# Program-order issue of the sync-queue loads in the opening section (x, adaLN weights, first conv projections)

A Trainium2 kernel in Tile, reviewed for correctness before it was run.

## The reference

~~~python
import jax, jax.numpy as jnp
from jax import lax
import numpy as np
D_MODEL = 1024
BATCH = 1
SEQ = 512
DEPTH = 1
N_RET_HEADS = 8
RET_HEAD_DIM = D_MODEL // N_RET_HEADS
RET_WIDTH = N_RET_HEADS * RET_HEAD_DIM
RET_CHUNK = 128
ROPE_BASE = 10000.0
CONV_WIDTH = D_MODEL
CONV_GROUPS = 8
CONV_K = 3
FFN_HIDDEN = -(-8 * D_MODEL // (3 * 256)) * 256
EPS = 1e-6
N_MOD = 6
IN_SPLITS = [RET_WIDTH, RET_WIDTH, RET_WIDTH, RET_WIDTH,
             CONV_WIDTH, CONV_WIDTH, CONV_WIDTH,
             D_MODEL, D_MODEL]
IN_COLS = sum(IN_SPLITS)
kernel_name = "hybrid_retention_shortconv_block"
def rmsnorm(x, g):
    xf = x.astype(jnp.float32)
    y = xf * lax.rsqrt(jnp.mean(xf * xf, axis=-1, keepdims=True) + EPS)
    return (y * g.astype(jnp.float32)).astype(x.dtype)
def head_layernorm(y):
    yf = y.astype(jnp.float32)
    mu = jnp.mean(yf, axis=-1, keepdims=True)
    var = jnp.mean((yf - mu) ** 2, axis=-1, keepdims=True)
    return ((yf - mu) * lax.rsqrt(var + EPS)).astype(y.dtype)
def modulate(h, shift, scale):
    return h * (1.0 + scale[:, None, :]) + shift[:, None, :]
def rope(t, cos, sin):
    t1, t2 = jnp.split(t, 2, axis=-1)
    out = jnp.concatenate([t1 * cos - t2 * sin, t1 * sin + t2 * cos], axis=-1)
    return out.astype(t.dtype)
def retention_chunkwise(q, k, v, log_gamma):
    B, S, H, d = q.shape
    N = S // RET_CHUNK
    def to_chunks(t):
        return t.reshape(B, N, RET_CHUNK, H, t.shape[-1]).transpose(0, 3, 1, 2, 4)
    qc, kc, vc = to_chunks(q), to_chunks(k), to_chunks(v)
    idx = jnp.arange(RET_CHUNK, dtype=jnp.float32)
    rel = idx[:, None] - idx[None, :]
    lg = log_gamma[:, None, None]
    dmask = jnp.where(rel >= 0, jnp.exp(lg * jnp.maximum(rel, 0.0)), 0.0)
    scores = jnp.einsum('bhncd,bhnmd->bhncm', qc, kc) * dmask[None, :, None]
    inner = jnp.einsum('bhncm,bhnme->bhnce', scores, vc)
    zeta = jnp.exp(log_gamma[:, None] * (RET_CHUNK - 1 - idx)[None, :])
    kv = jnp.einsum('bhncd,bhnce->bhnde', kc * zeta[None, :, None, :, None], vc)
    chunk_decay = jnp.exp(log_gamma * RET_CHUNK)[None, :, None, None]
    def step(R, kv_n):
        return R * chunk_decay + kv_n, R
    _, R_prev = lax.scan(step, jnp.zeros_like(kv[:, :, 0]), kv.transpose(2, 0, 1, 3, 4))
    R_prev = R_prev.transpose(1, 2, 0, 3, 4)
    xi = jnp.exp(log_gamma[:, None] * (idx + 1.0)[None, :])
    cross = jnp.einsum('bhncd,bhnde->bhnce', qc, R_prev) * xi[None, :, None, :, None]
    out = inner + cross
    return out.transpose(0, 2, 3, 1, 4).reshape(B, S, H, vc.shape[-1])
def setup_inputs(seed: int = 0) -> dict:
    key = jax.random.key(seed)
    ks = jax.random.split(key, 20)
    D = D_MODEL
    nrm = lambda k, shape, fan_in, s=1.0: s * jax.random.normal(k, shape, jnp.float32) * fan_in ** -0.5
    x = jax.random.normal(ks[0], (BATCH, SEQ, D), jnp.float32)
    c = jax.random.normal(ks[1], (BATCH, D), jnp.float32)
    positions = jnp.broadcast_to(jnp.arange(SEQ, dtype=jnp.int32)[None, :], (BATCH, SEQ))
    return {
        "x": x,
        "c": c,
        "positions": positions,
        "ada_w": nrm(ks[2], (DEPTH, D, N_MOD * D), D, 0.1),
        "ada_b": 0.02 * jax.random.normal(ks[3], (DEPTH, N_MOD * D), jnp.float32),
        "norm_mix_g": 1.0 + 0.02 * jax.random.normal(ks[4], (DEPTH, D), jnp.float32),
        "w_in": nrm(ks[5], (DEPTH, D, IN_COLS), D),
        "conv_w": nrm(ks[6], (DEPTH, CONV_K, CONV_WIDTH), CONV_K),
        "ret_w_out": nrm(ks[7], (DEPTH, RET_WIDTH, D), RET_WIDTH),
        "conv_w_out": nrm(ks[8], (DEPTH, CONV_WIDTH, D), CONV_WIDTH),
        "mix_w_out": nrm(ks[9], (DEPTH, D, D), D),
        "norm_ffn_g": 1.0 + 0.02 * jax.random.normal(ks[10], (DEPTH, D), jnp.float32),
        "ffn_w_gate": nrm(ks[11], (DEPTH, D, FFN_HIDDEN), D),
        "ffn_w_up": nrm(ks[12], (DEPTH, D, FFN_HIDDEN), D),
        "ffn_w_down": nrm(ks[13], (DEPTH, FFN_HIDDEN, D), FFN_HIDDEN),
        "final_norm_g": 1.0 + 0.02 * jax.random.normal(ks[14], (D,), jnp.float32),
    }
def reference(x, c, positions, ada_w, ada_b, norm_mix_g, w_in, conv_w, ret_w_out,
              conv_w_out, mix_w_out, norm_ffn_g, ffn_w_gate, ffn_w_up, ffn_w_down,
              final_norm_g):
    B, S, D = x.shape
    H, d = N_RET_HEADS, RET_HEAD_DIM
    log_gamma = jnp.log(1.0 - 2.0 ** (-5.0 - jnp.arange(H, dtype=jnp.float32)))
    inv_freq = 1.0 / (ROPE_BASE ** (jnp.arange(0, d, 2, dtype=jnp.float32) / d))
    ang = positions.astype(jnp.float32)[..., None] * inv_freq
    cos, sin = jnp.cos(ang)[:, :, None, :], jnp.sin(ang)[:, :, None, :]
    split_pts = list(np.cumsum(IN_SPLITS)[:-1])
    cs = jax.nn.silu(c)
    for l in range(DEPTH):
        mod = cs @ ada_w[l] + ada_b[l]
        sh_m, sc_m, gt_m, sh_f, sc_f, gt_f = jnp.split(mod, N_MOD, axis=-1)
        h = modulate(rmsnorm(x, norm_mix_g[l]), sh_m, sc_m)
        proj = h @ w_in[l]
        q, k, v, g_ret, b_cv, c_cv, u_cv, g_a, g_b = jnp.split(proj, split_pts, axis=-1)
        q = rope(q.reshape(B, S, H, d), cos, sin)
        k = rope(k.reshape(B, S, H, d), cos, sin) * (d ** -0.5)
        v = v.reshape(B, S, H, d)
        y_ret = head_layernorm(retention_chunkwise(q, k, v, log_gamma)).reshape(B, S, RET_WIDTH)
        y_a = (jax.nn.silu(g_ret) * y_ret) @ ret_w_out[l]
        u = c_cv * u_cv
        u_pad = jnp.pad(u, ((0, 0), (CONV_K - 1, 0), (0, 0)))
        w = conv_w[l]
        conv = u_pad[:, 0:S] * w[0]
        for tap in range(1, CONV_K):
            conv = conv + u_pad[:, tap:tap + S] * w[tap]
        y_b = (b_cv * conv) @ conv_w_out[l]
        merged = jax.nn.sigmoid(g_a) * y_a + jax.nn.sigmoid(g_b) * y_b
        x = x + gt_m[:, None, :] * (merged @ mix_w_out[l])
        h = modulate(rmsnorm(x, norm_ffn_g[l]), sh_f, sc_f)
        f = (jax.nn.silu(h @ ffn_w_gate[l]) * (h @ ffn_w_up[l])) @ ffn_w_down[l]
        x = x + gt_f[:, None, :] * f
    return rmsnorm(x, final_norm_g)
_drawn_inputs = setup_inputs
def setup_inputs(seed=0):
    import zlib
    import numpy as np
    out = dict(_drawn_inputs(seed))
    spreads = {}
    factors = {'ada_b': 3.287,
     'norm_mix_g': 8.0,
     'ret_w_out': 2.746,
     'norm_ffn_g': 64.0,
     'final_norm_g': 8.292}
    for name, (base, spread) in spreads.items():
        noise = np.random.default_rng([zlib.crc32(name.encode()), seed]).standard_normal(out[name].shape)
        drawn = base * np.exp(spread * noise) if base else spread * noise
        out[name] = __import__('jax').numpy.asarray(drawn.astype(out[name].dtype))
    for name, factor in factors.items():
        out[name] = (out[name] * factor).astype(out[name].dtype)
    return out
~~~

## The kernel before

This version passed the check below.

~~~python
import math
from contextlib import ExitStack
import numpy as np
import concourse.bass as bass
import concourse.tile as tile
from concourse import mybir
from concourse.masks import make_identity
from concourse._compat import with_exitstack
F32 = mybir.dt.float32
F32R = mybir.dt.float32r
BF16 = mybir.dt.bfloat16
I32 = mybir.dt.int32
AF = mybir.ActivationFunctionType
ALU = mybir.AluOpType
AX = mybir.AxisListType
P = 128
S = 512
D = 1024
H = 8
KT = D // P
NT = S // P
FFN = 2816
NF = FFN // P
EPS = 1e-6
TWOPI = 2.0 * math.pi
MAGIC = 1.5 * 2.0**23
HALF = 0.4999999
COL = {n: i * D for i, n in enumerate(("q", "k", "v", "g", "b", "c", "u", "ga", "gb"))}
ADA = {n: i * D for i, n in enumerate(("sh_m", "sc_m", "gt_m", "sh_f", "sc_f", "gt_f"))}
def inv_two_pi_parts():
    from fractions import Fraction
    rest = Fraction("0.15915494309189533576888376337251436203445964574045644874766734405889679763")
    parts = []
    for _ in range(5):
        m, e = math.frexp(float(rest))
        p = math.ldexp(round(m * 4096), e - 12)
        parts.append(p)
        rest -= Fraction(p)
    return parts
class InTurn:
    def __init__(self, tc, engine):
        self.tc, self.engine, self.strict, self.last = tc, engine, False, None
    def __getattr__(self, name):
        op = getattr(self.engine, name)
        def run(*args, **kw):
            if self.strict and self.last is not None:
                with self.tc.issue_after(self.last.ins):
                    self.last = op(*args, **kw)
            else:
                self.last = op(*args, **kw)
            return self.last
        return run
@with_exitstack
def block_kernel(ctx, tc, x, c, positions, ada_w, ada_b, norm_mix_g, w_in, conv_w, ret_w_out,
                 conv_w_out, mix_w_out, norm_ffn_g, ffn_w_gate, ffn_w_up, ffn_w_down,
                 final_norm_g, inv_freq, decay, out):
    nc = tc.nc
    pe, vec, act, pool = (InTurn(tc, e) for e in (nc.tensor, nc.vector, nc.scalar, nc.gpsimd))
    mm, transpose = pe.matmul, pe.transpose
    cp = ctx.enter_context(tc.tile_pool(name="cp", bufs=1))
    hp = ctx.enter_context(tc.tile_pool(name="hp", bufs=1))
    wp = ctx.enter_context(tc.tile_pool(name="wp", bufs=4))
    tp = ctx.enter_context(tc.tile_pool(name="tp", bufs=32))
    sp = ctx.enter_context(tc.tile_pool(name="sp", bufs=4))
    ps = ctx.enter_context(tc.tile_pool(name="ps", bufs=4, space=bass.MemoryType.PSUM))
    def slot(name, dt=F32, shape=None):
        return tp.tile(shape or [P, S], dt, tag="slot", name=name)
    def scr(name, dt=F32, shape=None):
        return tp.tile(shape or [P, S], dt, tag="scr", bufs=12, name=name)
    def misc(name, dt=F32):
        return tp.tile([P, S], dt, tag="misc", bufs=6, name=name)
    def acc(name):
        return ps.tile([P, S], F32, tag="acc", bufs=4, name=name)
    def aux(name, shape=None):
        return ps.tile(shape or [P, S], F32, tag="aux", bufs=2, name=name)
    def pv(name):
        return ps.tile([P, S], F32, tag="pv", bufs=2, name=name)
    def load_raw(src, k0, nk, n0, nn, name):
        t = wp.tile([P, nk, nn], F32, tag="raw", bufs=3, name=name)
        with tc.issue_after(load_raw.last.ins):
            load_raw.last = nc.sync.dma_start(
                t, src[k0 * P:(k0 + nk) * P, n0:n0 + nn].rearrange("(k p) n -> p k n", p=P))
        return t
    def split(view, shape, name, eng=None):
        hi = wp.tile(shape, F32R, tag="hi", name=name + "_h")
        act.copy(hi, view)
        lo = wp.tile(shape, F32R, tag="lo", name=name + "_l")
        (eng or vec).tensor_tensor(lo, view, hi.bitcast(F32), ALU.subtract)
        return hi, lo
    def split_act(src, name, hi=None, lo=None, eng=None):
        hi = slot(name + "_h", F32R) if hi is None else hi
        lo = slot(name + "_l", F32R) if lo is None else lo
        act.copy(hi, src)
        (eng or vec).tensor_tensor(lo, src, hi.bitcast(F32), ALU.subtract)
        return hi, lo
    def mm3(o, wh, wl, xh, xl, first, last):
        mm(o, lhsT=wl, rhs=xh, start=first, stop=False)
        mm(o, lhsT=wh, rhs=xl, start=False, stop=False)
        mm(o, lhsT=wh, rhs=xh, start=False, stop=last)
    HS = S // 2
    c_sb = cp.tile([P, KT], F32, name="c_sb")
    nc.sync.dma_start(c_sb, c.rearrange("o (p k) -> (o p) k", p=P))
    rows = cp.tile([P, P], F32, name="rows")
    vec.memset(rows, 0.0)
    R_ADA, R_GM, R_GF, R_CW = 0, 48, 56, 64
    small = nc.gpsimd
    pool.strict = True
    eps_t = cp.tile([P, 1], F32, name="eps_t")
    pool.memset(eps_t, EPS)
    ident = cp.tile([P, P], F32, name="ident")
    make_identity(nc, ident)
    ones32 = cp.tile([P, P], F32, name="ones32")
    pool.memset(ones32, 1.0)
    pool.strict = False
    blk = cp.tile([P, P], F32, name="blk")
    posi = cp.tile([P, HS], I32, name="posi")
    ivf = cp.tile([P, 1], F32, name="ivf")
    with tc.issue_after(pool.last.ins):
        small.dma_start(rows[0:48], ada_b.rearrange("o (r p) -> (o r) p", p=P))
        small.dma_start(rows[48:56], norm_mix_g.rearrange("o (r p) -> (o r) p", p=P))
        small.dma_start(rows[56:64], norm_ffn_g.rearrange("o (r p) -> (o r) p", p=P))
        small.dma_start(rows[64:88], conv_w.rearrange("o t (r p) -> (o t r) p", p=P))
        for i in range(2):
            small.dma_start(posi[64 * i:64 * i + 64],
                            positions[0, HS * i:HS * (i + 1)].partition_broadcast(64))
        small.dma_start(ivf, inv_freq.rearrange("(f o) -> f o", o=1))
        pool.memset(blk, 0.0)
        pool.memset(blk[0:64, 0:64], 1.0)
        pool.memset(blk[64:128, 64:128], 1.0)
    x2 = x[0].rearrange("(t p) (h n) -> t h p n", p=P, n=S)
    cs = cp.tile([P, KT], F32, name="cs")
    act.activation(cs, c_sb, AF.Silu)
    warm = cp.tile([P, 1], F32, name="warm")
    with tc.issue_after(act.last.ins):
        act.activation(warm, eps_t, AF.Sqrt)
    blkr = cp.tile([P, P], F32R, name="blkr")
    onesr = cp.tile([P, P], F32R, name="onesr")
    vecs = []
    def rows_by_feature():
        tr = aux("tr_rows")
        transpose(tr[:, 0:P], rows, ident)
        vecs.append(cp.tile([P, P], F32, name="vecs"))
        act.copy(vecs[0], tr[:, 0:P])
    aw = ada_w[0].rearrange("(p k) n -> p k n", p=P)
    aw6 = ada_w[0].rearrange("(p k) (s n) -> p k s n", p=P, n=D)
    def ada_sum(pieces, n, name, a=None, k0=0):
        first = a is None
        if first:
            a = sp.tile([P, n], F32, tag="adaacc", bufs=2, name=f"acc_{name}")
        for k, piece in enumerate(pieces, k0):
            m = n // len(piece)
            for i, w in enumerate(piece):
                o = a[:, i * m:(i + 1) * m]
                if first and k == k0:
                    vec.tensor_scalar_mul(o, w, cs[:, k:k + 1])
                else:
                    vec.scalar_tensor_tensor(o, w, cs[:, k:k + 1], o, ALU.mult, ALU.add)
        return a
    mod = {}
    for f in ("m", "f"):
        mod["a_" + f] = cp.tile([P, KT], F32, name="a_" + f)
        mod["s_" + f] = cp.tile([P, KT], F32, name="s_" + f)
    ada_raw = {}
    def ada_load(f, j, n):
        s0 = 0 if f == "m" else 3
        cols = slice(j * P, (j + n) * P)
        pieces = []
        if n == 1:
            raw = wp.tile([P, KT, 2, P], F32, tag="raw", bufs=3, name=f"ada_{f}{j}")
            for k in range(0, KT, 4):
                for i in range(2):
                    load_raw.last = nc.sync.dma_start(raw[:, k:k + 4, i],
                                                      aw6[:, k:k + 4, s0 + i, cols])
            pieces = [[raw[:, k].rearrange("p s n -> p (s n)")] for k in range(KT)]
        else:
            for k in range(0, KT, 4):
                raw = wp.tile([P, 4, 2, n * P], F32, tag="raw", bufs=3, name=f"ada_{f}{j}_{k}")
                for q, i in ((q, i) for q in range(0, 4, 2) for i in range(2)):
                    load_raw.last = nc.sync.dma_start(raw[:, q:q + 2, i],
                                                      aw6[:, k + q:k + q + 2, s0 + i, cols])
                pieces += [[raw[:, q].rearrange("p s n -> p (s n)")] for q in range(4)]
        ada_raw[f, j] = pieces
    def mod_first(pt, pieces, k0):
        for k in range(k0, k0 + 4):
            for i in range(2):
                mm(pt[:, i:i + 1], lhsT=pieces[k][0][:, i * P:(i + 1) * P], rhs=cs[:, k:k + 1],
                   start=k == 0 and i == 0, stop=k == KT - 1 and i == 1)
    def mod_vecs(f, j, n, a=None, pt=None):
        if pt is None:
            pt = aux(f"mod_{f}{j}")
            a = ada_sum(ada_raw.pop((f, j)), 2 * n * P, f"{f}{j}") if a is None else a
            for i in range(2 * n):
                mm(pt[:, i:i + 1], lhsT=a[:, i * P:(i + 1) * P], rhs=ones32[:, 0:1],
                   start=True, stop=True)
        r0 = R_ADA + ADA["sc_" + f] // P + j
        r1 = R_ADA + ADA["sh_" + f] // P + j
        g0 = (R_GM if f == "m" else R_GF) + j
        av = mod["a_" + f][:, j:j + n]
        vec.tensor_tensor(av, pt[:, n:2 * n], vecs[0][:, r0:r0 + n], ALU.add)
        vec.scalar_tensor_tensor(av, av, 1.0, vecs[0][:, g0:g0 + n], ALU.add, ALU.mult)
        vec.tensor_tensor(mod["s_" + f][:, j:j + n], pt[:, 0:n], vecs[0][:, r1:r1 + n], ALU.add)
    def half_ss(part, s, h, name):
        junk = sp.tile([P, S], BF16, tag="junk", bufs=2, name=f"{name}_j{h}")
        act.activation(junk[:, 0:part.shape[-1]], part, AF.Square, accum_out=s[:, h:h + 1])
    def row_rstd(s, name):
        r = sp.tile([P, 1], F32, tag="rr", name=name + "_r")
        vec.tensor_tensor(r, s[:, 0:1], s[:, 1:2], ALU.add)
        act.activation(r, r, AF.Sqrt, scale=1.0 / D, bias=eps_t)
        vec.reciprocal(r, r)
        return r
    ang, angh, ah = misc("ang"), misc("angh", F32R), misc("ah")
    fr, fy, ft = misc("fr"), misc("fy"), misc("ft")
    ivp = inv_two_pi_parts()
    def to_frac(o, a, scale, n):
        yield vec.tensor_scalar(fy[:, 0:n], a, scale, MAGIC, ALU.mult, ALU.add)
        yield vec.tensor_scalar(fy[:, 0:n], fy[:, 0:n], 1.0, -MAGIC, ALU.mult, ALU.add)
        if scale != 1.0:
            yield vec.tensor_scalar(o, a, scale, 0.0, ALU.mult, ALU.add)
            a = o
        yield vec.tensor_tensor(o, a, fy[:, 0:n], ALU.subtract)
    def add_scaled(o, a, scale):
        return vec.scalar_tensor_tensor(o, a, scale, o, ALU.mult, ALU.add)
    def rotary_steps():
        yield vec.tensor_copy(ang[:, 0:HS], posi)
        yield vec.tensor_scalar(ang[:, 0:HS], ang[:, 0:HS], ivf, None, ALU.mult)
        yield vec.tensor_copy(angh[:, 0:HS], ang[:, 0:HS])
        yield vec.tensor_copy(ah[:, 0:HS], angh[:, 0:HS].bitcast(F32))
        yield vec.tensor_tensor(ah[:, HS:S], ang[:, 0:HS], ah[:, 0:HS], ALU.subtract)
        f = fr[:, 0:HS]
        yield from to_frac(fr, ah, ivp[0], S)
        yield from to_frac(fr, fr, 1.0, S)
        yield from to_frac(ft, ah, ivp[1], S)
        yield vec.tensor_tensor(fr, fr, ft, ALU.add)
        yield from to_frac(ft[:, 0:HS], ah[:, 0:HS], ivp[2], HS)
        yield vec.tensor_tensor(f, f, ft[:, 0:HS], ALU.add)
        yield vec.tensor_tensor(f, f, fr[:, HS:S], ALU.add)
        yield add_scaled(f, ah[:, HS:S], ivp[2])
        yield add_scaled(f, ah[:, 0:HS], ivp[3])
        yield add_scaled(f, ah[:, HS:S], ivp[3])
        yield add_scaled(f, ah[:, 0:HS], ivp[4])
        yield from to_frac(f, f, 1.0, HS)
        yield vec.tensor_scalar(fr[:, HS:S], f, 1.0, 0.25, ALU.mult, ALU.add)
        yield from to_frac(fr[:, HS:S], fr[:, HS:S], 1.0, HS)
        yield vec.tensor_scalar(fr, fr, HALF, -HALF, ALU.min, ALU.max)
    rot = rotary_steps()
    def rotary(n):
        for _, _ in zip(range(n), rot):
            pass
    wi = w_in[0]
    xs = [[None] * 2 for _ in range(NT)]
    w_raw = {}
    def x_load():
        for t in range(NT):
            xt = wp.tile([P, 2, S], F32, tag="hi", name=f"x_{t}")
            xs[t] = [xt[:, h] for h in range(2)] + [xt.rearrange("p h n -> p (h n)")]
            load_raw.last = nc.sync.dma_start(xs[t][2], x[0, t * P:(t + 1) * P, :])
    def w_load(k):
        for n in "cub":
            w_raw[n, k] = scr(f"w_{n}0_{k}", F32, [P, 2, 2 * P])
            load_raw.last = nc.sync.dma_start(
                w_raw[n, k], wi[k * P:(k + 2) * P, COL[n]:COL[n] + 2 * P].rearrange(
                    "(k p) n -> p k n", p=P))
    pe.strict = pool.strict = act.strict = vec.strict = True
    def busy(n):
        pt = aux("busy")
        for _ in range(n):
            mm(pt[:, 0:P], lhsT=ident, rhs=ident, start=True, stop=True)
    Hh = hp.tile([P, KT, S], F32R, tag="Hh", name="Hh")
    Hl = hp.tile([P, KT, S], F32R, tag="Hl", name="Hl")
    xT = [wp.tile([P, 2, S], F32, tag="lo", name=f"xT_{k}") for k in range(0, KT, 2)]
    ssq = sp.tile([P, NT], F32, tag="ssq", bufs=1, name="ssq")
    r4 = sp.tile([P, NT], F32, tag="r4", bufs=1, name="r4")
    txs = {}
    def x_squares(t):
        junk = scr(f"n1_{t}", BF16, [P, D])
        if t == 1:
            vec.scalar_tensor_tensor(junk, xs[t][2], 1.0, xs[t][2], ALU.mult, ALU.mult,
                                     accum_out=ssq[:, t:t + 1])
        else:
            act.activation(junk, xs[t][2], AF.Square, accum_out=ssq[:, t:t + 1])
        act.activation(r4[:, t:t + 1], ssq[:, t:t + 1], AF.Sqrt, scale=1.0 / D, bias=eps_t)
    def x_scaled(t):
        r = r4[:, t:t + 1]
        vec.reciprocal(r, r)
        vec.tensor_scalar_mul(xs[t][2], xs[t][2], r)
        for h in range(2):
            txs[t, h] = (pv if t == 2 else acc)(f"tx_{t}{h}").rearrange("p (k n) -> p k n", n=P)
            for k in range(4):
                transpose(txs[t, h][:, k], xs[t][h][:, k * P:(k + 1) * P], ident)
    def x_by_feature(t):
        for h in range(2):
            for q in range(2):
                o = xT[2 * h + q][:, :, t * P:(t + 1) * P]
                i = txs[t, h][:, 2 * q:2 * q + 2]
                if h:
                    vec.tensor_copy(o, i)
                else:
                    act.copy(o, i)
    x_load()
    ada_load("m", 0, 1)
    w_load(0)
    ada_load("m", 1, 1)
    ada_load("m", 2, 2)
    w_load(2)
    busy(16)
    x_squares(0)
    x_squares(1)
    x_scaled(0)
    x_scaled(1)
    x_squares(2)
    x_by_feature(0)
    x_scaled(2)
    x_squares(3)
    rows_by_feature()
    x_by_feature(1)
    mod0 = aux("mod_m0")
    pieces = ada_raw.pop(("m", 0))
    mod_first(mod0, pieces, 0)
    x_scaled(3)
    x_by_feature(2)
    x_by_feature(3)
    mod_first(mod0, pieces, 4)
    mod_vecs("m", 0, 1, pt=mod0)
    busy(8)
    grp = [(n, i) for n in "cub" for i in range(2)]
    gps = {}
    for i, g in enumerate(grp):
        gps[g] = acc(f"p_{g[0]}0{g[1]}") if i < 4 else pv(f"p_{g[0]}0{g[1]}")
    wt, raws = {}, {}
    hist = []
    hlast = []
    def w_hi(n, k):
        raws[n, k] = w_raw.pop((n, k))
        wt[n, k] = [slot(f"w_{n}0_{k}_{z}", F32R, [P, 2, 2 * P]) for z in "hl"]
        act.copy(wt[n, k][0], raws[n, k])
    def w_lo(n, k):
        hi, lo = wt[n, k]
        vec.tensor_tensor(lo, raws.pop((n, k)), hi.bitcast(F32), ALU.subtract)
    h32 = {}
    def h_hi(k):
        h32[k] = xT[k // 2][:, k % 2]
        av, sv = mod["a_m"][:, k:k + 1], mod["s_m"][:, k:k + 1]
        act.activation(h32[k], h32[k], AF.Identity, scale=av, bias=sv)
        hist.append(act.copy(Hh[:, k, :], h32[k]))
    def h_lo(k):
        hlast.append(vec.tensor_tensor(Hl[:, k, :], h32.pop(k), Hh[:, k, :].bitcast(F32),
                                       ALU.subtract))
    sums = {}
    def some_sums(j, n, k0, k1):
        if j < KT:
            part = ada_raw["m", j][k0:k1]
            sums[j] = ada_sum(part, 2 * n * P, f"m{j}", sums.get(j), k0)
    def products(k):
        ops = []
        for part in range(3):
            at = k == 0 and part == 0, k == KT - 1 and part == 2
            x = (Hl if part == 2 else Hh)[:, k, :]
            for n, i in grp:
                w = wt[n, k - k % 2][1 if part == 0 else 0][:, k % 2, :]
                ops.append((gps[n, i], w[:, i * P:(i + 1) * P], x, at, (n, i)))
        if k == KT - 1:
            ops.sort(key=lambda o: grp.index(o[4]))
        for o, w, x, (first, last), _ in ops:
            yield mm(o, lhsT=w, rhs=x, start=first, stop=last)
    def run(steps, n):
        for _, _ in zip(range(n), steps):
            pass
    w_hi("c", 0)
    w_hi("u", 0)
    w_lo("c", 0)
    h_hi(0)
    w_lo("u", 0)
    w_hi("b", 0)
    w_lo("b", 0)
    h_lo(0)
    act.copy(blkr, blk)
    act.copy(onesr, ones32)
    steps = products(0)
    run(steps, 12)
    some_sums(1, 1, 0, KT)
    mod_vecs("m", 1, 1, sums[1])
    h_hi(1)
    run(steps, 6)
    some_sums(2, 2, 0, 2)
    h_lo(1)
    for j in range(2, KT, 2):
        if j + 2 < KT:
            ada_load("m", j + 2, 2)
            w_load(j + 2)
        steps = products(j - 1)
        run(steps, 8)
        some_sums(j, 2, 4 if j > 2 else 2, KT)
        for n in "cub":
            w_hi(n, j)
        w_lo("c", j)
        w_lo("u", j)
        mod_vecs("m", j, 2, sums[j])
        w_lo("b", j)
        h_hi(j)
        run(steps, 10)
        some_sums(j + 2, 2, 0, 2)
        h_lo(j)
        run(products(j), 18)
        h_hi(j + 1)
        some_sums(j + 2, 2, 2, 4)
        h_lo(j + 1)
    run(products(KT - 1), 18)
    pe.strict = pool.strict = act.strict = vec.strict = False
    gate_w = {}
    def gate_split(p, i):
        if i == 0:
            gate_w[p] = load_raw(wi, 0, KT, COL["g"] + 2 * p * P, 2 * P, f"w_g{p}").rearrange(
                "p k (h e c) -> p k h e c", h=2, e=2)
        hi, lo = split(gate_w[p][:, :, :, i, :], [P, KT, 2, 64], f"w_g{p}{i}")
        gate_w[p, i] = [w.rearrange("p k h c -> p k (h c)") for w in (hi, lo)]
    first_v = []
    with tc.issue_after(hist[-1].ins), tc.issue_after(hlast[-1].ins):
        raw = load_raw(wi, 0, KT, COL["v"], 2 * P, "w_v0")
        for h in range(2):
            first_v.append(split(raw[:, 4 * h:4 * h + 4, :], [P, 4, 2 * P], f"w_v0{h}"))
    hist.append(act.last)
    with tc.issue_after(vec.last.ins):
        rotary(1)
    vec.strict = True
    rotary(99)
    vec.strict = False
    later = []
    def after(n, fn):
        later.append([n, fn])
    def tick():
        due = [e for e in later if e[0] <= 1]
        later[:] = [[n - 1, fn] for n, fn in later if n > 1]
        for _, fn in due:
            fn()
    conv_in = [None] * KT
    def conv_taps(p, i, pt, u, cv):
        vec.tensor_tensor(u, pt, u, ALU.mult)
        f = 2 * p + i
        cw = [vecs[0][:, R_CW + 8 * t + f:R_CW + 8 * t + f + 1] for t in range(3)]
        vec.tensor_scalar_mul(cv, u, cw[2])
        vec.scalar_tensor_tensor(cv[:, 1:S], u[:, 0:S - 1], cw[1], cv[:, 1:S], ALU.mult, ALU.add)
        vec.scalar_tensor_tensor(cv[:, 2:S], u[:, 0:S - 2], cw[0], cv[:, 2:S], ALU.mult, ALU.add)
    cv0 = []
    cc = [scr(f"c0{i}") for i in range(2)]
    for i in range(2):
        act.copy(cc[i], gps["c", i])
    for i in range(2):
        cv0.append(misc(f"cv{i}"))
        conv_taps(0, i, gps["u", i], cc[i], cv0[i])
    for i in range(2):
        vec.tensor_tensor(cv0[i], gps["b", i], cv0[i], ALU.mult)
    ropeC = cp.tile([P, S], F32, name="ropeC")
    ropeS = cp.tile([P, S], F32, name="ropeS")
    def rope_tables():
        for half in range(2):
            a0 = slice(half * 64, half * 64 + 64)
            for dup in range(2):
                o0 = slice(dup * 64, dup * 64 + 64)
                t0 = slice(half * HS, half * HS + HS)
                with tc.issue_after(hist[-1].ins):
                    act.activation(ropeC[o0, t0], fr[a0, HS:S], AF.Sin, scale=TWOPI)
                    act.activation(ropeS[o0, t0], fr[a0, 0:HS], AF.Sin,
                                   scale=TWOPI if dup == 0 else -TWOPI)
    def rope(pt, name):
        a = scr(name + "_a")
        b = scr(name + "_b")
        vec.tensor_tensor(a, pt, ropeC, ALU.mult)
        vec.tensor_tensor(b[0:64], pt[64:128], ropeS[64:128], ALU.mult)
        vec.tensor_tensor(b[64:128], pt[0:64], ropeS[0:64], ALU.mult)
        vec.tensor_tensor(a, a, b, ALU.add)
        return split_act(a, name)
    def value(pt, name, into, b):
        pt = pt.rearrange("p (q n) -> p q n", n=P)
        mean = sp.tile([P, NT], F32, tag="vm", name=name + "_m")
        vec.tensor_reduce(mean, pt, axis=AX.X, op=ALU.add)
        vec.tensor_scalar_mul(mean, mean, 1.0 / P)
        vc = scr(name + "_c", F32, [P, NT, P])
        vec.tensor_tensor(vc, pt, mean.unsqueeze(2).to_broadcast([P, NT, P]), ALU.subtract)
        into[b] = split_act(vc, name, slot(name + "_h", F32R, [P, NT, P]),
                            slot(name + "_l", F32R, [P, NT, P]))
    def value_proj(p, eng=None):
        ws = first_v
        if p:
            raw = load_raw(wi, 0, KT, COL["v"] + 2 * p * P, 2 * P, f"w_v{p}")
            ws = [split(raw[:, 4 * s:4 * s + 4, :], [P, 4, 2 * P], f"w_v{p}{s}", eng)
                  for s in range(2)]
        for b in range(2):
            pt = acc(f"p_v{p}{b}")
            for k in range(KT):
                wh, wl = (w[:, k % 4, :] for w in ws[k // 4])
                for t in range(2):
                    ts = slice((2 * b + t) * P, (2 * b + t + 1) * P)
                    o = pt[:, 2 * t * P:2 * (t + 1) * P]
                    mm(o, lhsT=Hl[:, k, ts], rhs=wh, start=k == 0 and t == 0, stop=False)
                    mm(o, lhsT=Hh[:, k, ts], rhs=wl, start=False, stop=False)
                    mm(o, lhsT=Hh[:, k, ts], rhs=wh, start=False, stop=k == KT - 1 and t == 1)
            yield b, pt
            tick()
    def fm_gemm(pt, wh, wl, Ah, Al, ts=slice(0, S)):
        for k in range(KT):
            xh, xl = (Ah[:, k, ts], Al[:, k, ts]) if Al is not None else Ah[k]
            kh, kl = (wh[k], wl[k]) if isinstance(wh, list) else (wh[:, k, :], wl[:, k, :])
            mm3(pt[:, ts], kh, kl, xh, xl, k == 0, k == KT - 1)
        return pt
    def proj(src, col, Ah, Al, name, eng=None):
        raw = load_raw(src, 0, KT, col, 2 * P, "w_" + name)
        for i in range(2):
            wh, wl = split(raw[:, :, i * P:(i + 1) * P], [P, KT, P], f"w_{name}{i}", eng)
            yield i, fm_gemm(acc(f"p_{name}{i}"), wh, wl, Ah, Al)
            tick()
    def gate_proj(p):
        for i in range(2):
            gate_split(p, i)
            wh, wl = gate_w.pop((p, i))
            yield i, fm_gemm(acc(f"p_g{p}{i}"), wh, wl, Hh, Hl)
            tick()
    ret_in = [None] * H
    def retention(p, kk, qq, vv, gg):
        dec, ys, sm = {}, {}, {}
        yh = [scr(f"y{p}_{e}") for e in range(2)]
        sqs = {}
        def scores(u):
            i, j = divmod(u, NT)
            n = S - j * P
            if j == 0:
                dec[i] = misc(f"dec{2 * p + i}")
                with tc.issue_after(load_raw.last.ins):
                    nc.sync.dma_start(dec[i], decay[2 * p + i])
            st = aux(f"st{p}_{u}")
            mm3(st[:, 0:n], kk[i][0][:, j * P:(j + 1) * P], kk[i][1][:, j * P:(j + 1) * P],
                qq[i][0][:, j * P:], qq[i][1][:, j * P:], True, True)
            s32 = scr(f"sm{p}_{u}")
            vec.tensor_tensor(s32[:, 0:n], st[:, 0:n], dec[i][:, 0:n], ALU.mult)
            sh, sl = scr(f"sh{p}_{u}", F32R), scr(f"sl{p}_{u}", F32R)
            sm[u] = split_act(s32[:, 0:n], "", sh[:, 0:n], sl[:, 0:n])
        def values(u):
            i, j = divmod(u, NT)
            if j == 0:
                ys[i] = pv(f"y{p}{i}")
            vh, vl = (v[:, 2 * (j % 2) + i, :] for v in vv[j // 2])
            mm3(ys[i][:, j * P:], vh, vl, sm[u][0], sm[u][1], j == 0, j == NT - 1)
            if j == NT - 1:
                for e in range(2):
                    act.copy(yh[e][64 * i:64 * i + 64], ys[i][64 * e:64 * e + 64])
        def squares():
            sq = [scr(f"sq{p}{e}") for e in range(2)]
            for e in range(2):
                act.activation(sq[e], yh[e], AF.Square)
            vec.tensor_tensor(sq[0], sq[0], sq[1], ALU.add)
            sqs[0] = split_act(sq[0], "", scr(f"sq{p}_h", F32R), scr(f"sq{p}_l", F32R))
        rstd = [None]
        def variance():
            var = aux(f"var{p}")
            mm(var, lhsT=blkr, rhs=sqs[0][1], start=True, stop=False)
            mm(var, lhsT=blkr, rhs=sqs[0][0], start=False, stop=True)
            rstd[0] = scr(f"rstd{p}")
            act.activation(rstd[0], var, AF.Sqrt, scale=1.0 / P, bias=eps_t)
            vec.reciprocal(rstd[0], rstd[0])
            for e in range(2):
                yn = scr(f"yn{p}{e}")
                vec.tensor_tensor(yn, yh[e], gg[e], ALU.mult)
                vec.tensor_tensor(yn, yn, rstd[0], ALU.mult)
                ret_in[2 * p + e] = split_act(yn, f"ri{2 * p + e}")
        def step(u):
            if u < 8:
                scores(u)
            if u >= 1:
                values(u - 1)
        for u in range(9):
            after(2 + u, lambda u=u: step(u))
        after(11, squares)
        after(12, variance)
    for p in range(H // 2):
        kk, qq, vv, gg = {}, {}, {}, {}
        for i, pt in value_proj(p, pool if p == 1 else None):
            value(pt, f"v{p}{i}", vv, i)
        if p == 0:
            rope_tables()
        for i, pt in proj(wi, COL["k"] + 2 * p * P, Hh, Hl, f"k{p}"):
            kk[i] = rope(pt, f"k{p}{i}")
        for i, pt in proj(wi, COL["q"] + 2 * p * P, Hh, Hl, f"q{p}"):
            qq[i] = rope(pt, f"q{p}{i}")
        retention(p, kk, qq, vv, gg)
        for i, pt in gate_proj(p):
            gg[i] = slot(f"g{p}{i}")
            act.activation(gg[i], pt, AF.Silu)
    for i in range(2):
        conv_in[i] = split_act(cv0[i], f"ci{i}")
    for p in range(1, KT // 2):
        cc, uu = {}, {}
        for i, pt in proj(wi, COL["c"] + 2 * p * P, Hh, Hl, f"c{p}"):
            cc[i] = scr(f"c{p}{i}")
            act.copy(cc[i], pt)
        for i, pt in proj(wi, COL["u"] + 2 * p * P, Hh, Hl, f"u{p}"):
            uu[i] = scr(f"cv{2 * p + i}")
            conv_taps(p, i, pt, cc[i], uu[i])
        for i, pt in proj(wi, COL["b"] + 2 * p * P, Hh, Hl, f"b{p}"):
            vec.tensor_tensor(uu[i], pt, uu[i], ALU.mult)
            conv_in[2 * p + i] = split_act(uu[i], f"ci{2 * p + i}")
    def ret_out(p):
        raw = wp.tile([P, KT, 2 * P], F32, tag="raw", bufs=3, name=f"w_ya{p}")
        src = ret_w_out[0, :, 2 * p * P:2 * (p + 1) * P].rearrange(
            "(q h e c) n -> h e c q n", h=2, e=2, c=64)
        dst = raw.rearrange("p (q e) n -> p e q n", e=2)
        for h in range(2):
            for e in range(2):
                load_raw.last = nc.sync.dma_start(dst[64 * h:64 * h + 64, e], src[h, e])
        for i in range(2):
            wh, wl = split(raw[:, :, i * P:(i + 1) * P], [P, KT, P], f"w_ya{p}{i}")
            yield i, fm_gemm(acc(f"p_ya{p}{i}"), wh, wl, ret_in, None)
            tick()
    m_a = [None] * KT
    merged = [None] * KT
    for p in range(KT // 2):
        sg = {}
        for i, pt in proj(wi, COL["ga"] + 2 * p * P, Hh, Hl, f"ga{p}"):
            sg[i] = scr(f"sga{p}{i}")
            act.activation(sg[i], pt, AF.Sigmoid)
        for i, pt in ret_out(p):
            vec.tensor_tensor(sg[i], pt, sg[i], ALU.mult)
            m_a[2 * p + i] = sg[i]
        ada_load("f", 2 * p, 2)
        mod_vecs("f", 2 * p, 2)
    gate = {}
    def gate_vec(name):
        gate[name] = [misc(f"{name}_{h}") for h in range(2)]
        for h in range(2):
            with tc.issue_after(load_raw.last.ins):
                nc.sync.dma_start(
                    gate[name][h],
                    ada_b[0, ADA[name] + h * S:ADA[name] + (h + 1) * S].partition_broadcast(P))
        parts = {}
        def summed(j):
            raw = wp.tile([P, KT, 2 * P], F32, tag="raw", bufs=3, name=f"ada_{name}{j}")
            col = ADA[name] + 2 * j * P
            load_raw.last = nc.sync.dma_start(raw, aw[:, :, col:col + 2 * P])
            a = ada_sum([[raw[:, k]] for k in range(KT)], 2 * P, f"{name}{j}")
            gh = sp.tile([P, 2 * P], F32R, tag="gh", bufs=1, name=f"gh_{name}{j}")
            gl = sp.tile([P, 2 * P], F32R, tag="gl", bufs=1, name=f"gl_{name}{j}")
            parts[j] = split_act(a, "", gh, gl)
        def spread(j):
            gh, gl = parts.pop(j)
            pt = aux(f"gp_{name}{j}")
            mm(pt[:, 0:2 * P], lhsT=onesr, rhs=gl, start=True, stop=False)
            mm(pt[:, 0:2 * P], lhsT=onesr, rhs=gh, start=False, stop=True)
            gv = gate[name][j // 2][:, (j % 2) * 2 * P:(j % 2 + 1) * 2 * P]
            vec.tensor_tensor(gv, gv, pt[:, 0:2 * P], ALU.add)
        for j in range(4):
            after(2 * j + 1, lambda j=j: summed(j))
            after(2 * j + 2, lambda j=j: spread(j))
    for p in range(KT // 2):
        sg = {}
        for i, pt in proj(wi, COL["gb"] + 2 * p * P, Hh, Hl, f"gb{p}"):
            sg[i] = scr(f"sgb{p}{i}")
            act.activation(sg[i], pt, AF.Sigmoid)
        for i, pt in proj(conv_w_out[0], 2 * p * P, conv_in, None, f"yb{p}"):
            f = 2 * p + i
            vec.tensor_tensor(sg[i], pt, sg[i], ALU.mult)
            vec.tensor_tensor(sg[i], sg[i], m_a[f], ALU.add)
            merged[f] = split_act(sg[i], f"mg{f}")
        if p == 0:
            gate_vec("gt_m")
    def tm_gemm(src, acts, k0, nk, h, groups, early, name, cut=False):
        ws = []
        for kc in range(0, nk, 4):
            m = min(4, nk - kc)
            raw = load_raw(src, k0 + kc, m, h * S, S, f"w_{name}{h}_{kc}")
            for s in range(0, m, 2):
                ws.append(split(raw[:, s:s + 2, :], [P, 2, S], f"w_{name}{h}_{kc + s}"))
        parts = [(t, slice(0, S)) for t in range(NT)]
        if cut:
            parts[-1:] = [(NT - 1, slice(i * HS, (i + 1) * HS)) for i in range(2)]
        def one(k, i):
            t, cs = parts[i]
            wh, wl = ws[k // 2][0][:, k % 2, cs], ws[k // 2][1][:, k % 2, cs]
            ah, al = acts[k]
            ts = slice(t * P, (t + 1) * P)
            o = groups[i][:, cs]
            mm(o, lhsT=al[:, ts], rhs=wh, start=k == 0, stop=False)
            mm(o, lhsT=ah[:, ts], rhs=wl, start=False, stop=False)
            mm(o, lhsT=ah[:, ts], rhs=wh, start=False, stop=k == nk - 1)
        for k in range(early):
            for i in range(len(parts)):
                one(k, i)
        for i, part in enumerate(parts):
            for k in range(early, nk):
                one(k, i)
            yield part if cut else part[0]
    x1 = [[slot(f"x1_{t}_{h}") for h in range(2)] for t in range(NT)]
    with tc.issue_after(load_raw.last.ins):
        for t in range(NT):
            for h in range(2):
                nc.sync.dma_start(x1[t][h], x2[t, h])
    def add_gated(t, h, pt, g, cs=slice(0, S)):
        d = scr(f"dx_{g}{t}{h}_{cs.start}")[:, cs]
        vec.tensor_tensor(d, pt[:, cs], gate[g][h][:, cs], ALU.mult)
        vec.tensor_tensor(x1[t][h][:, cs], x1[t][h][:, cs], d, ALU.add)
    Gh = hp.tile([P, KT, S], F32R, tag="Hh", name="Gh")
    Gl = hp.tile([P, KT, S], F32R, tag="Hl", name="Gl")
    ss2 = [sp.tile([P, 2], F32, tag="ss", name=f"n2s_{t}") for t in range(NT)]
    def norm2(t):
        r = row_rstd(ss2[t], f"n2_{t}")
        xn = []
        for h in range(2):
            xn.append(scr(f"xn2_{t}{h}"))
            vec.tensor_scalar_mul(xn[h], x1[t][h], r)
        def rest():
            ts = slice(t * P, (t + 1) * P)
            for h in range(2):
                tx = aux(f"tx2_{t}{h}", [P, 4, P])
                for k in range(4):
                    nc.tensor.transpose(tx[:, k, :], xn[h][:, k * P:(k + 1) * P], ident)
                ks = slice(4 * h, 4 * h + 4)
                h32 = scr(f"h232_{t}{h}", F32, [P, 4, P])
                for k in range(4):
                    q = slice(4 * h + k, 4 * h + k + 1)
                    if k % 2:
                        act.activation(h32[:, k, :], tx[:, k, :], AF.Identity,
                                       scale=mod["a_f"][:, q], bias=mod["s_f"][:, q])
                    else:
                        vec.tensor_scalar(h32[:, k, :], tx[:, k, :], mod["a_f"][:, q],
                                          mod["s_f"][:, q], ALU.mult, ALU.add)
                act.copy(Gh[:, ks, ts], h32)
                vec.tensor_tensor(Gl[:, ks, ts], h32, Gh[:, ks, ts].bitcast(F32), ALU.subtract)
        after(1, rest)
    early_w = []
    raw = load_raw(ffn_w_gate[0], 0, KT, 0, 2 * P, "w_fg0")
    for i in range(2):
        wh, wl = [], []
        for k in range(0, KT, 4):
            h, l = split_act(raw[:, k:k + 4, i * P:(i + 1) * P], "",
                             slot(f"w_fg0{i}_{k}h", F32R, [P, 4, P]),
                             slot(f"w_fg0{i}_{k}l", F32R, [P, 4, P]))
            wh += [h[:, q, :] for q in range(4)]
            wl += [l[:, q, :] for q in range(4)]
        early_w.append((wh, wl))
    for h in range(2):
        groups = [acc(f"mix{h}_{t}") for t in range(NT)]
        for t in tm_gemm(mix_w_out[0], merged, 0, KT, h, groups, 4 if h == 0 else 0, "mix"):
            tick()
            add_gated(t, h, groups[t], "gt_m")
            half_ss(x1[t][h], ss2[t], h, f"n2_{t}")
            if h == 1:
                norm2(t)
    def first_ffn():
        ws, pts = list(early_w), [acc(f"p_fg0{i}") for i in range(2)]
        raw = load_raw(ffn_w_up[0], 0, KT, 0, 2 * P, "w_fu0")
        for i in range(2):
            ws.append(split(raw[:, :, i * P:(i + 1) * P], [P, KT, P], f"w_fu0{i}", pool))
            pts.append(acc(f"p_fu0{i}"))
        for half in range(2):
            for i in range(4):
                fm_gemm(pts[i], ws[i][0], ws[i][1], Gh, Gl, slice(half * HS, half * HS + HS))
                if half == 0 and i == 0:
                    tick()
                if half == 1 and i >= 2:
                    yield i - 2, pts[i - 2], pts[i]
    def swiglu(col):
        if col == 0:
            for i, pg, pu in first_ffn():
                g = scr(f"fg{col}_{i}")
                act.activation(g, pg, AF.Silu)
                vec.tensor_tensor(g, pu, g, ALU.mult)
                yield split_act(g, f"fa{i}")
            return
        gg = {}
        for i, pt in proj(ffn_w_gate[0], col, Gh, Gl, f"fg{col}"):
            gg[i] = scr(f"fg{col}_{i}")
            act.activation(gg[i], pt, AF.Silu)
        for i, pt in proj(ffn_w_up[0], col, Gh, Gl, f"fu{col}"):
            vec.tensor_tensor(gg[i], pt, gg[i], ALU.mult)
            yield split_act(gg[i], f"fa{col}_{i}")
    o2 = out[0].rearrange("(t p) (h n) -> t h p n", p=P, n=S)
    ss3 = [sp.tile([P, 3], F32, tag="ss3", name=f"nfs_{t}") for t in range(NT)]
    PARTS = ((0, 12), (12, 10))
    for part, (f0, nf) in enumerate(PARTS):
        af = []
        for q in range(nf // 2):
            af += swiglu((f0 + 2 * q) * P)
            if part == 0 and q == 2:
                gate_vec("gt_f")
        for h in range(2):
            groups = [acc(f"dn{part}{h}_{t}") for t in range(NT)]
            if part == 1 and h == 0:
                fg = [misc(f"fg_{i}") for i in range(2)]
                for i in range(2):
                    with tc.issue_after(load_raw.last.ins):
                        nc.sync.dma_start(
                            fg[i], final_norm_g[i * S:(i + 1) * S].partition_broadcast(P))
            if part == 0 or h == 0:
                for t in tm_gemm(ffn_w_down[0], af, f0, nf, h, groups, nf - 4, f"dn{part}"):
                    add_gated(t, h, groups[t], "gt_f")
                    if part == 1:
                        half_ss(x1[t][h], ss3[t], h, f"nf_{t}")
                        vec.tensor_tensor(x1[t][h], x1[t][h], fg[h], ALU.mult)
                continue
            groups.append(aux("dn_last"))
            xg = {}
            for t, cs in tm_gemm(ffn_w_down[0], af, f0, nf, h, groups, nf - 6, f"dn{part}", True):
                add_gated(t, h, groups[NT if cs.start else t], "gt_f", cs)
                half_ss(x1[t][h][:, cs], ss3[t], 1 + cs.start // HS, f"nf_{t}")
                if cs.start == 0:
                    xg[t] = scr(f"xg_{t}")
                else:
                    vec.tensor_tensor(ss3[t][:, 1:2], ss3[t][:, 0:1], ss3[t][:, 1:2], ALU.add)
                vec.tensor_tensor(xg[t][:, cs], x1[t][h][:, cs], fg[h][:, cs], ALU.mult)
                if cs.stop < S:
                    continue
                r = row_rstd(ss3[t][:, cs.start // HS:], f"nf_{t}")
                for i in (1, 0):
                    o = scr(f"o_{t}{i}")
                    if i:
                        vec.tensor_scalar_mul(o, xg[t], r)
                    else:
                        act.mul(o, x1[t][0], r)
                    nc.sync.dma_start(o2[t, i], o)
_INS = ["x", "c", "positions", "ada_w", "ada_b", "norm_mix_g", "w_in", "conv_w", "ret_w_out",
        "conv_w_out", "mix_w_out", "norm_ffn_g", "ffn_w_gate", "ffn_w_up", "ffn_w_down",
        "final_norm_g"]
def shape_constants():
    e = np.arange(0, P, 2, dtype=np.float32) / np.float32(P)
    inv_freq = np.float32(1) / np.power(10000.0, e.astype(np.float64)).astype(np.float32)
    lg = np.log(1.0 - 2.0 ** (-5.0 - np.arange(H))).astype(np.float32).astype(np.float64)
    rel = np.arange(S)[None, :] - np.arange(P)[:, None]
    dec = np.exp(lg[:, None, None] * np.maximum(rel, 0)[None]) * (rel >= 0)[None] * P**-0.5
    return np.tile(inv_freq, 2), dec.astype(np.float32)
def kernel(**inputs):
    import concourse.bacc as bacc
    from concourse.bass_utils import run_bass_kernel_spmd
    nc = bacc.Bacc("TRN2", target_bir_lowering=False, num_devices=1)
    arrays, args = {}, []
    given = {n: np.ascontiguousarray(inputs[n]) for n in _INS}
    given["inv_freq"], given["decay"] = shape_constants()
    for name, a in given.items():
        arrays[f"in_{name}_dram"] = a
        args.append(nc.dram_tensor(f"in_{name}_dram", a.shape, mybir.dt.from_np(a.dtype),
                                   kind="ExternalInput").ap())
    args.append(nc.dram_tensor("out_0_dram", (1, S, D), F32, kind="ExternalOutput").ap())
    with tile.TileContext(nc) as tc:
        block_kernel(tc, *args)
    r = run_bass_kernel_spmd(nc, [arrays], core_ids=[0])
    return r.results[0]["out_0_dram"]
~~~

## The change

The opening section already pins the instruction order of the tensor, vector, scalar and GpSimd engines through `InTurn`. The change wraps the sync engine the same way, so the x, adaLN and c/u/b weight loads leave the queue in the order the code lists them. The most urgent bytes then arrive first, and the scheduler cannot move a later load ahead of an earlier one. The arithmetic is left as it was, and the strict mode is switched off again after the first conv projection.

~~~diff
--- before.py
+++ after.py
@@ -54,9 +54,10 @@
 def block_kernel(ctx, tc, x, c, positions, ada_w, ada_b, norm_mix_g, w_in, conv_w, ret_w_out,
                  conv_w_out, mix_w_out, norm_ffn_g, ffn_w_gate, ffn_w_up, ffn_w_down,
                  final_norm_g, inv_freq, decay, out):
     nc = tc.nc
-    pe, vec, act, pool = (InTurn(tc, e) for e in (nc.tensor, nc.vector, nc.scalar, nc.gpsimd))
+    pe, vec, act, pool, sync = (InTurn(tc, e) for e in (nc.tensor, nc.vector, nc.scalar, nc.gpsimd,
+                                                        nc.sync))
     mm, transpose = pe.matmul, pe.transpose
     cp = ctx.enter_context(tc.tile_pool(name="cp", bufs=1))
     hp = ctx.enter_context(tc.tile_pool(name="hp", bufs=1))
     wp = ctx.enter_context(tc.tile_pool(name="wp", bufs=4))
@@ -98,9 +99,9 @@
         mm(o, lhsT=wh, rhs=xl, start=False, stop=False)
         mm(o, lhsT=wh, rhs=xh, start=False, stop=last)
     HS = S // 2
     c_sb = cp.tile([P, KT], F32, name="c_sb")
-    nc.sync.dma_start(c_sb, c.rearrange("o (p k) -> (o p) k", p=P))
+    sync.dma_start(c_sb, c.rearrange("o (p k) -> (o p) k", p=P))
     rows = cp.tile([P, P], F32, name="rows")
     vec.memset(rows, 0.0)
     R_ADA, R_GM, R_GF, R_CW = 0, 48, 56, 64
     small = nc.gpsimd
@@ -168,16 +169,16 @@
         if n == 1:
             raw = wp.tile([P, KT, 2, P], F32, tag="raw", bufs=3, name=f"ada_{f}{j}")
             for k in range(0, KT, 4):
                 for i in range(2):
-                    load_raw.last = nc.sync.dma_start(raw[:, k:k + 4, i],
+                    load_raw.last = sync.dma_start(raw[:, k:k + 4, i],
                                                       aw6[:, k:k + 4, s0 + i, cols])
             pieces = [[raw[:, k].rearrange("p s n -> p (s n)")] for k in range(KT)]
         else:
             for k in range(0, KT, 4):
                 raw = wp.tile([P, 4, 2, n * P], F32, tag="raw", bufs=3, name=f"ada_{f}{j}_{k}")
                 for q, i in ((q, i) for q in range(0, 4, 2) for i in range(2)):
-                    load_raw.last = nc.sync.dma_start(raw[:, q:q + 2, i],
+                    load_raw.last = sync.dma_start(raw[:, q:q + 2, i],
                                                       aw6[:, k + q:k + q + 2, s0 + i, cols])
                 pieces += [[raw[:, q].rearrange("p s n -> p (s n)")] for q in range(4)]
         ada_raw[f, j] = pieces
     def mod_first(pt, pieces, k0):
@@ -252,16 +253,16 @@
     def x_load():
         for t in range(NT):
             xt = wp.tile([P, 2, S], F32, tag="hi", name=f"x_{t}")
             xs[t] = [xt[:, h] for h in range(2)] + [xt.rearrange("p h n -> p (h n)")]
-            load_raw.last = nc.sync.dma_start(xs[t][2], x[0, t * P:(t + 1) * P, :])
+            load_raw.last = sync.dma_start(xs[t][2], x[0, t * P:(t + 1) * P, :])
     def w_load(k):
         for n in "cub":
             w_raw[n, k] = scr(f"w_{n}0_{k}", F32, [P, 2, 2 * P])
-            load_raw.last = nc.sync.dma_start(
+            load_raw.last = sync.dma_start(
                 w_raw[n, k], wi[k * P:(k + 2) * P, COL[n]:COL[n] + 2 * P].rearrange(
                     "(k p) n -> p k n", p=P))
-    pe.strict = pool.strict = act.strict = vec.strict = True
+    pe.strict = pool.strict = act.strict = vec.strict = sync.strict = True
     def busy(n):
         pt = aux("busy")
         for _ in range(n):
             mm(pt[:, 0:P], lhsT=ident, rhs=ident, start=True, stop=True)
@@ -404,9 +405,9 @@
         h_hi(j + 1)
         some_sums(j + 2, 2, 2, 4)
         h_lo(j + 1)
     run(products(KT - 1), 18)
-    pe.strict = pool.strict = act.strict = vec.strict = False
+    pe.strict = pool.strict = act.strict = vec.strict = sync.strict = False
     gate_w = {}
     def gate_split(p, i):
         if i == 0:
             gate_w[p] = load_raw(wi, 0, KT, COL["g"] + 2 * p * P, 2 * P, f"w_g{p}").rearrange(
~~~

## The check

The check is the build for the chip, then a run in the instruction-level simulator with its race detector on. The run must end, and the outputs must be finite and agree with the reference within bounds. The ways it can end:

A. it passes
B. a data race: two accesses to the same memory (SBUF, PSUM or DRAM) that nothing orders, a PSUM bank conflict among them
C. a semaphore race: a wait that different increments can meet, or an increment or clear that is not ordered with a wait and can change what the wait sees
D. deadlock or hang: instructions wait on each other for ever, whether the build finds the cycle, the simulator stops, or the run times out
E. NaN or inf turns up in an output or on the way
F. wrong values: finite, but they differ from the reference by more than the check allows
G. a read of memory that was never written or still holds another tile's data, or an access out of bounds
H. the build refuses the kernel: no space, an operand or instruction that the hardware rules do not allow, or a check of the builder such as low-precision accumulation
I. the chip stops the program with an error

## The review, before the run

The arithmetic, operands, shapes and dtypes are unchanged. The only new thing is a chain of ordering edges among the sync DMAs between `sync.strict = True` and `sync.strict = False`. The edges cannot remove a semaphore, so races, PSUM conflicts and numerics stand as in the version that passed. The risk is that the chain closes a cycle with slot waits and with the four engine chains already present.

**Sync order in the strict section.**
- `x_load()`: 4 DMAs.
- `ada_load("m", 0, 1)`: 4 DMAs into one raw tile.
- `w_load(0)`: 3 DMAs into three scr tiles.
- `ada_load("m", 1, 1)`: 4 DMAs into one raw tile.
- `ada_load("m", 2, 2)`: 8 DMAs into two raw tiles.
- `w_load(2)`: 3 DMAs into three scr tiles.

**Raw slots.** The tag "raw" has `bufs=3`. `ada_m0`, `ada_m1` and `ada_m2_0` take all three, and `ada_m2_4` is the fourth. It needs a release.
- `ada_m0` is read only by `mod_first(mod0, pieces, 0)` and `mod_first(mod0, pieces, 4)`, so it is freed only after the second of these.
- `ada_m1` is freed by `some_sums(1, 1, 0, KT)` and `ada_m2_0` by `some_sums(2, 2, …)`. Both come later still in the strict vector order.

**What the release of `ada_m0` needs.** `pe.strict` is on, so `mod_first(…, 4)` follows the transposes of `x_scaled(0)` to `x_scaled(3)`. Each transpose reads `xs[t]` scaled by `r4`, which comes from `ssq`. That is the accumulator output of the square in `x_squares(t)`, and this instruction also writes `junk = scr(f"n1_{t}", …)`. Hence no `n1_0`, no transposes and no release.

**Scr slots.** The tag has `bufs=12`. Demand at this point is 3 (`w_load(0)`) + 3 (`w_load(2)`) + 4 (n1) = 10, so capacity is sufficient. The order is the problem. Tiles of one tag get their first writes in code order, and `w_load(2)` stands before `x_squares(0)`. So `n1_0` must wait until `w_c0_2`, `w_u0_2` and `w_b0_2` have been first written.

**The cycle after the change.**
1. `n1_0` waits for the first writes of `w_load(2)` (scr order).
2. `w_load(2)` waits for the last DMA of `ada_m2_4` (the new sync chain).
3. `ada_m2_4` waits for the release of `ada_m0` (raw, 3 slots).
4. That release waits for `mod_first(…, 4)`, which waits on PE for the transposes of x.
5. The transposes wait for the reciprocal of `r4`, hence for `x_squares(0)`, which writes `n1_0`.

Before the change, link 2 did not exist. `w_load(2)` shares no data or slot with the ada tiles, so the scheduler could issue it while `ada_m2_4` waited. The scr order then moved on, x was normalised and `ada_m0` was freed. No other scr or raw tile breaks the loop: `w_c0_0`, `w_u0_0` and `w_b0_0` are already written, and free scr slots do not help when order is what blocks.

**Checked and safe.**
- `sync.last` is set by the `c_sb` load, so the first strict edge has a valid source on the same engine.
- `load_raw.last` still receives the instruction, because `run` returns `self.last`.
- The "hi" tag has 4 buffers for the four x tiles and "lo" has 4 for `xT`; neither is touched.
- `w_load(0)` precedes every blocked DMA, so the c/u/b tiles for k = 0 are not part of the cycle.
- After strict mode ends, `ada_load("f", …)` runs without the chain; the direct `nc.sync` calls are unaffected.
- The DMAs inside the `j` loop (`ada_load("m", j + 2, 2)` before `w_load(j + 2)`) never get their turn.

The least trusted place is the pair `ada_load("m", 2, 2)` followed by `w_load(2)`, ahead of `x_squares(0)`. The only escape would be a scheduler that lets `n1_0` take a free scr slot ahead of the unwritten `w_load(2)` tiles. The failure should appear while the kernel is built, before any simulation.

Chances: A 9, B 1, C 1, D 86, E 0, F 1, G 1, H 1, I 0.

Forecast: D.

## The result

The version deadlocked.

~~~text
DeadlockException: Deadlock detected!
Tile ada_m2_4_152 (needed by I-153, InstDMACopy from kernel.py::48) is waiting for a slot of tag 'raw' of pool 'wp' (bufs=3); all of that tag's slots are held by ada_m0_131, ada_m1_142, ada_m2_0_147.
If the tiles on a line above must be live at the same time, raise bufs= for their tag or give some of them another tag.
  line 840, in kernel: with tile.TileContext(nc) as tc:
~~~

## The repair

A later version passed the same check. Against the failing version:

~~~diff
--- before.py
+++ after.py
@@ -301,8 +301,6 @@
     ada_load("m", 0, 1)
     w_load(0)
     ada_load("m", 1, 1)
-    ada_load("m", 2, 2)
-    w_load(2)
     busy(16)
     x_squares(0)
     x_squares(1)
@@ -322,6 +320,8 @@
     x_by_feature(3)
     mod_first(mod0, pieces, 4)
     mod_vecs("m", 0, 1, pt=mod0)
+    ada_load("m", 2, 2)
+    w_load(2)
     busy(8)
     grp = [(n, i) for n in "cub" for i in range(2)]
     gps = {}
~~~

## Which parts matter

Each of these was run through the same check:

- only the part of the repair at lines 325 to 325 (from `busy(8)`) of the failing version: passed the check

## Why

The change adds one relation: while `sync.strict` is on, each `sync.dma_start` is issued after the previous one. Nothing in the listed order of loads was moved to suit that.

Code order in the opening section:
1. `x_load()`, then `ada_load("m", 0, 1)`, which writes `ada_m0`.
2. `w_load(0)`, then `ada_load("m", 1, 1)`, which writes `ada_m1`.
3. `ada_load("m", 2, 2)`, which writes `ada_m2_0` and then `ada_m2_4`.
4. `w_load(2)`, which writes three tiles of tag `scr`.
5. `busy(16)`, then `x_squares(0)`, which writes the `scr` tile `n1_0`.
6. Later, `mod_first(mod0, pieces, 0)` and, after `x_scaled(3)`, `mod_first(mod0, pieces, 4)`. These are the only readers of `ada_m0`.

Tag `raw` has `bufs=3`. The three holders `ada_m0`, `ada_m1` and `ada_m2_0` come first in the code. The waiter `ada_m2_4` comes next, and the readers that free the holders come after it. This is the wait the message reports.

A wait on a later reader is harmless as long as that reader does not depend on the waiter. Here it does:
- `mod_first(mod0, pieces, 4)` is held in order on the tensor engine behind the transposes of `x_scaled`.
- Those transposes need `r4`, and so the square in `x_squares(0)`, which also writes `n1_0`.
- `n1_0` shares tag `scr` with the tiles of `w_load(2)`. First writes of one tag keep code order, so `n1_0` must follow them. Space is not the limit: 3 + 3 + 4 = 10 tiles against `bufs=12`.
- `w_load(2)` now has to be issued after the last DMA of `ada_m2_4`.

The other two holders offer no way out. `ada_m1` is read by `some_sums(1, 1, 0, KT)`, and `ada_m2_0` by the sums for j = 2. Both stand later in the strict vector order, behind the x work.

Before the change, the last link was absent. `w_load(2)` could pass the blocked `ada_m2_4`, which let `n1_0` and the x work go on until `ada_m0` was freed.

The repair moves `ada_load("m", 2, 2)` and `w_load(2)` to just before `busy(8)`, after `mod_vecs("m", 0, 1, pt=mod0)`. `n1_0` to `n1_3` then precede the tiles of `w_load(2)` in tag `scr`. Both readers of `ada_m0` precede `ada_m2_4` in the code, and neither depends on it. This removes the cycle itself and leaves the strict order and `bufs=3` as they were.

The run of a part shows that the insertion before `busy(8)` is enough by itself. Both early calls then remain, but the later calls overwrite `ada_raw["m", 2]` and the `w_raw` entries, so nothing reads the early tiles. A tile without readers can be released after its own writes. The early `ada_m2_4` can therefore take the slot of the early `ada_m2_0`, and the chain moves on. The deletion is not needed to pass; it drops loads whose data is never used. The deletion alone was not run; `some_sums(2, 2, 0, 2)` would then look up a key of `ada_raw` that does not exist.

The message names only the `raw` wait. The repair supports the `scr` link: it leaves the order of the sync loads and of the `raw` tiles unchanged, and of the links above it takes away only the `scr` order, though it also moves both calls later in the code. The insertion alone leaves that order in place for the early tiles and takes away the wait of the early `ada_m2_4` for `ada_m0`. By the same reasoning, moving only `w_load(2)` behind the `x_squares` calls, or placing it before `ada_load("m", 2, 2)`, should also break the cycle (not run).

## On a chip

The build stopped, so no program reached a chip, and one link of the cycle (first writes of a tag in code order) is a rule of the builder rather than of the hardware. If a program did carry these circular waits, it would hang: the Trainium skill's page "Debugging Trainium Hangs" lists an unsatisfiable set of dependencies as a cause.

## The review in hindsight

The review named the fault and the letter. The deciding step was to follow the release of the oldest `raw` tile past its readers: "`n1_0` waits for the first writes of `w_load(2)` (scr order)", joined to "`w_load(2)` waits for the last DMA of `ada_m2_4` (the new sync chain)". It also separated capacity from order, counting 10 tiles against 12 slots and still finding the block.

It predicted both the waiting tile and the three holders that the message prints. It also placed the failure in the build.

Its account of why the earlier version passed, that `w_load(2)` could be issued while `ada_m2_4` waited, agrees with the runs. No run isolates that link. No real flaw shows in the argument.

## What to carry to other kernels

When a change forces a queue into program order, go through its loads and find each one that must wait for a slot. Then follow the reader that frees the slot, and check that it needs nothing placed behind that load in the same queue. Include links made by shared tags: a scratch tile can be held back by an earlier, still unwritten tile of its tag even when slots are free. A load that needs a slot is safer in the code after the readers that release that slot, as the repair places it here.
